# A change to a kernel

A Trainium2 kernel in raw Bass. Each change is traced through the code before it is run; then its result is given, and at the end why.

## The inputs

From the reference program:

~~~python
D_MODEL = 1024
BATCH = 1
SEQ = 512
DEPTH = 1
CONV_WIDTH = D_MODEL // 2
CONV_KERNEL = 31
N_HEADS = 8
HEAD_DIM = 64
ATT_WIDTH = N_HEADS * HEAD_DIM
N_BRANCH = 2
D_FF = -(-8 * D_MODEL // (3 * 256)) * 256
IN_COLS = 2 * CONV_WIDTH + 3 * ATT_WIDTH + N_BRANCH * D_MODEL
Q_BLOCK = 128
EPS = 1e-6
FOX_HEADS = 8
FOX_WIDTH = FOX_HEADS * HEAD_DIM
DIFF_HEADS = 4
DIFF_QK_DIM = 64
DIFF_V_DIM = 2 * DIFF_QK_DIM
DIFF_WIDTH = DIFF_HEADS * DIFF_V_DIM
MIX_WIDTH = FOX_WIDTH + DIFF_WIDTH
D_FF_2 = ((8 * D_MODEL + 767) // 768) * 256
BLOCK_Q = 128
NEG_INF = -1e30
SPLIT_SIZES = (
    FOX_WIDTH,
    FOX_WIDTH,
    FOX_WIDTH,
    FOX_HEADS,
    2 * DIFF_HEADS * DIFF_QK_DIM,
    2 * DIFF_HEADS * DIFF_QK_DIM,
    DIFF_WIDTH,
)
IN_WIDTH = sum(SPLIT_SIZES)
_drawn_inputs = setup_inputs
def setup_inputs(seed=0):
    out = dict(first_inputs(seed))
    for name, value in second_inputs(seed + 1).items():
        if name != "x":
            out[name + "_2"] = value
    return out
def setup_inputs(seed=0):
    import zlib
    import numpy as np
    out = dict(_drawn_inputs(seed))
    spreads = {}
    factors = {'pre_mix_g': 4.247,
     'post_mix_g': 4.002,
     'pre_ffn_g': 4.256,
     'post_ffn_g': 5.415,
     'conv_b': 4.513,
     'conv_ln_g': 7.31,
     'conv_ln_b': 7.859,
     'mix_norm_g_2': 4.346,
     'lambda_q1_2': 200.0,
     'lambda_k1_2': 4.554,
     'lambda_q2_2': 84.72,
     'lambda_k2_2': 23.272,
     'diff_norm_g_2': 24.225,
     'ffn_norm_g_2': 5.349,
     'final_norm_g_2': 23.182}
    for name, (base, spread) in spreads.items():
        noise = np.random.default_rng([zlib.crc32(name.encode()), seed]).standard_normal(out[name].shape)
        drawn = base * np.exp(spread * noise) if base else spread * noise
        out[name] = __import__('jax').numpy.asarray(drawn.astype(out[name].dtype))
    for name, factor in factors.items():
        out[name] = (out[name] * factor).astype(out[name].dtype)
    return out
~~~

## The kernel

This version passes the check below. Parts that the changes do not touch are left out, as marked.

~~~python
from contextlib import ExitStack
import concourse.bass as bass
from concourse import mybir
P = 128
D = 1024
SEQ = 512
KT = D // P
NB = SEQ // P
HEADS = 8
HD = 64
CT = 512 // P
TAPS = 31
PAD = TAPS - 1
FT = 2816 // P
# ... lines 15 to 32 left out
BY_SEVEN = FT - PLAIN
HALF = KT // 2
TOK = SEQ // 2
UNIT_AT, UNIT_W = (1, 3, 5, 0), (2, 2, 2, 1)
UNITS = [(0, 0), (0, 1), (0, 2)]
# ... lines 38 to 40 left out
UNIT_N = {u: n for n, u in enumerate(UNITS)}
COLS, NCOLS = {}, 0
for _name, _w in (("ada_b", 48), ("pre_mix_g", KT), ("post_mix_g", KT), ("pre_ffn_g", KT), ("post_ffn_g", KT),
                  ("mix_norm_g_2", KT), ("ffn_norm_g_2", KT), ("final_norm_g_2", KT), ("conv_w", CT * TAPS),
# ... lines 45 to 47 left out
STREAM = [("glu", 8), ("qk1", 8), ("v1", 4), ("gates", 16), ("merge", 8), ("wo", 8),
          ("ffn_in1", 2 * PLAIN), ("seven1", 4 * BY_SEVEN), ("ffn_out1", 22), ("qk2", 9), ("v2", 4), ("v3", 4),
          ("qk3", 8), ("wout_a", 4), ("wout_b", 4), ("ffn_in2", 2 * PLAIN), ("seven2", 4 * BY_SEVEN),
          ("ffn_out2", 22)]
# ... lines 52 to 74 left out
SLOT, SLOT_FREE, _last = [], [], []
for _p in range(N_PANELS):
    if _p in ASIDE:
        SLOT.append(RING + ASIDE[_p][0])
        SLOT_FREE.append(ASIDE[_p][1])
        continue
    SLOT.append(len(_last) % RING)
# ... lines 82 to 87 stand in the diff
def build(nc, t):
    f32, f32r, bf16, i32 = mybir.dt.float32, mybir.dt.float32r, mybir.dt.bfloat16, mybir.dt.int32
    ACT, ALU, AX = mybir.ActivationFunctionType, mybir.AluOpType, mybir.AxisListType
    ctx = ExitStack()
    with ctx:
        top = [(nc.sbuf_base + 63) // 64 * 64]
        def place(name, shape, dt, at=None):
# ... lines 95 to 102 left out
        K = 1024
# ... lines 104 to 119 left out
        ones_d = place("ones_d", [P, P], f32)
# ... lines 121 to 128 left out
        eps = place("eps", [P, 1], f32)
# ... lines 130 to 136 left out
        sq = [place(f"sq{i}", [P, SEQ], f32) for i in range(2)]
        acc = place("acc", [P, SEQ], f32)
        rstd_at = top[0]
        rstd = place("rstd", [P, SEQ], f32)
# ... lines 141 to 146 left out
        q_both, k_both, k_row = (place(n, [P, SEQ], f32r, at=c_at + 2 * K * i)
                                 for i, n in enumerate(("q_both", "k_both", "k_row")))
# ... lines 149 to 169 left out
        act_f = place("act_f", [P, FT, SEQ], f32, at=A0)
        act_lo = place("act_lo", [P, FT, SEQ], f32r, at=A0)
        act_hi = place("act_hi", [P, FT, SEQ], f32r, at=A0 + 44 * K)
# ... lines 173 to 177 left out
        s_lo = {n: place(f"{n}_lo", [P, HALF, TOK], f32r, at=A0 + (at + 4) * K) for n, at in S_AT.items()}
        s_f = {n: place(f"{n}_f", [P, HALF, TOK], f32, at=A0 + (at + 4) * K) for n, at in S_AT.items()}
        s_f["s3"] = place("s3_f", [P, HALF, TOK], f32, at=A0 + 24 * K)
        s_hi["s3"], s_lo["s3"] = h_hi[:, 0:HALF, TOK:SEQ], h_lo[:, 0:HALF, TOK:SEQ]
# ... lines 182 to 206 left out
        ps = ctx.enter_context(nc.psum_tensor("ps", [P, 8, SEQ], f32))
        def sem(name):
            return ctx.enter_context(nc.semaphore(name))
# ... lines 210 to 214 left out
        cols_in, c_in, x_again, lam_in, out_done = (sem("cols_in"), sem("c_in"), sem("x_again"),
                                                          sem("lam_in"), sem("out_done"))
# ... lines 217 to 220 left out
        sq_ready, sq_used, ms_log, rstd_ready = (sem("sq_ready"), sem("sq_used"), sem("ms_log"),
                                                 sem("rstd_ready"))
# ... lines 223 to 235 left out
        x_add = {n: sem(f"x_add_{n}") for n in ("wout_a", "wout_b", "ffn_out2")}
        out_done_of = {n: sem(f"out_done_{n}") for n in ("ffn_out1", "ffn_out2", "wout_a", "wout_b")}
        silu_of, prod_of, act_hi_of, act_lo_of = (
            {n: sem(f"{what}_{n}") for n in ("ffn_in1", "ffn_in2")} for what in ("silu", "prod", "act_hi", "act_lo"))
# ... lines 240 to 258 left out
                                                       sem("po_ready"))
        flog_b, flog_ln, fc_ready = sem("flog_b"), sem("flog_ln"), sem("fc_ready")
        lam_dot, lam_exp = sem("lam_dot"), sem("lam_exp")
        both_in, row_in = sem("both_in"), sem("row_in")
        twin2_in = [sem(f"twin2_in{i}") for i in range(2)]
        s_last = sem("s_last")
        dn_sq, dn_ms, dn_eps, dn_rstd, dn_o, dn_norm, dn_hi, dn_ready = (
# ... lines 266 to 271 stand in the diff
        QK = [0, 4, 1, 5, 2, 6, 3, 7]
        QK2_AT = [0, 1, 3, 4, 5, 6, 7, 8]
        K3_AT = [8, 9, 10, 11, 4, 5, 6, 7]
        C_BANK = [4, 5]
        QK1_BANK = [0, 1, 2, 3, 4, 5, 6, 7]
        V1_BANK = [3, 4, 5, 6]
        GATE_BANK = [7] * 9 + [0, 1, 2, 7, 0, 1, 2]
        MERGE_BANK = [(5, 6), (1, 2)]
        WO_BANK = [3, 4, 7, 0]
        OUT_BANK = [4, 5, 6, 7, 0, 1, 2, 3]
# ... lines 282 to 285 left out
        MS_BANK = {1: 7, 2: 5, 3: 6, 4: 0, 5: 1, 6: 6, 7: 0}
        CV_MEAN, CV_VAR = 3, 4
        ROW_BANK = [3, 2, 2, 6]
        MEAN_BANK = [6, 6, 2, 6]
        ROOT_2, ODD_2 = 2, 4
        BY_KEY = [(0, 0, 512), (1, 512, 896), (2, 896, 1280)]
        KEY_AT = [0, 512, 896, 1152]
# ... lines 293 to 298 stand in the diff
            return NB * n - max(n - TWIN_FROM, 0)
        def weights_of(n):
            return n + 1 if n < HEADS else HEADS + (n - HEADS) // 2 + 1
        def v_last(name, tt):
            return (v_done[name], tt + 1) if tt < NB - 1 else (panel_used, FIRST[name] + 4)
        def out_last(name, m):
            if m % 4 == 3:
                return panel_used, FIRST[name] + (FT * m + FT - 1) // 8 + 1
# ... lines 307 to 311 left out
        def unit_count(s, j, part):
            return 4 * BY_SEVEN * s + UNIT_N[j, part] + 1
        def unit_part(p):
            s, n = UNIT[p]
            j, part = UNITS[n]
            return quad(j, UNIT_AT[part], UNIT_W[part]), SEQ * UNIT_W[part], 4 * BY_SEVEN * s + 4 * j + part + 1
# ... lines 318 to 323 left out
        TAP_N = {cj: n for n, cj in enumerate(TAP_ORDER)}
# ... lines 325 to 327 left out
        def _(sp):
            sp.dma_start(c_all[0:1, :], t["c"].partition_broadcast(1)).then_inc(c_in, 16)
            for j in range(KT // 2):
                sp.dma_start(x[:, 2 * j:2 * j + 2, :], t["x"][:, 2 * j:2 * j + 2, :]).then_inc(x_pair[j], 16)
            def ada_pair(k):
                if k >= 4:
                    sp.wait_ge(ada_dots_done, 2 * (k - 4) + 2)
                for i in (KT + k, k):
                    sp.dma_start(ada0[:, i, :], t["ada"][i, :, :]).then_inc(ada_in[k % 4], 16)
            sp.dma_start(cols[:], t["cols"]).then_inc(cols_in, 16)
            ada_pair(0)
            def pair_in(s, j):
                if j >= 2:
                    sp.wait_ge(unit_lo, unit_count(s, j - 2, 2))
                elif s == 1:
                    sp.wait_ge(po_done, HEADS + DH)
                else:
                    sp.wait_ge(mg_a, KT)
                for n, at in ((0, 2), (1, 5)):
                    sp.dma_start(quad(j, at, 2), t[("ffn_in1", "ffn_in2")[s]][2 * (PLAIN + j) + n, :, :])\
                        .then_inc(quad_in[j % 2], 16)
            def both_halves(n):
                rows = slice(HD * (n % 2), HD * (n % 2) + HD)
                q_tile, k_tile = (n // 2, 4 + n // 2) if n < HEADS else (8, 4)
                upper, lower = slice(0, HD), slice(HD, P)
                if n == STACKED:
                    sp.wait_ge(lam_dot, 2)
                    sp.wait_ge(lo_of["qk2"], 5)
                else:
                    sp.wait_ge(*(lo_of["qk2"], 8) if n < HEADS else (lo_of["qk3"], 5))
                    sp.wait_ge(s_done, NB * n)
                for to, src, tile in ((k_both[upper, :], m_hi, k_tile), (k_both[lower, :], m_lo, k_tile),
                                      (q_both[upper, :], m_hi, q_tile), (q_both[lower, :], m_hi, q_tile)):
                    sp.dma_start(to.bitcast(f32), src[rows, tile, :].bitcast(f32)).then_inc(both_in, 16)
            for q, (name, i) in enumerate(ITEMS):
# ... lines 363 to 366 left out
                if (name, i) == ("ffn_in1", 1):
                    sp.wait_ge(mg_c, KT)
                    sp.dma_start(x[:], t["x"]).then_inc(x_again, 16)
# ... lines 370 to 374 left out
                if i == 0 and name in ("ffn_out1", "ffn_out2"):
                    for j in range(2, BY_SEVEN):
                        pair_in(int(name == "ffn_out2"), j)
                if 1 <= q < KT:
                    ada_pair(q)
                if q >= RAW:
                    sp.wait_ge(raw_used, q - RAW + 1)
# ... lines 382 to 391 stand in the diff
            nc.gpsimd.memset(ones_v[:], 1.0 / P).then_inc(consts, 1)
            nc.gpsimd.memset(eps[:], EPS).then_inc(consts, 1)
            nc.gpsimd.memset(ident[:], 0.0).then_inc(consts, 1)
            nc.gpsimd.memset(mask_kq[:], NEG).then_inc(consts, 1)
            nc.gpsimd.memset(mask_qk[:], NEG).then_inc(consts, 1)
            nc.gpsimd.memset(tri_f[:], -1.0).then_inc(consts, 1)
# ... lines 398 to 412 left out
            nc.gpsimd.tensor_scalar(mod_b[:], col("ada_b", KT, KT), 1.0, None, ALU.add).then_inc(mod_one, 1)
            pool.wait_ge(mod_one, 1)
            pool.wait_ge(mod_ready, 2)
            for k in range(1, KT):
                pool.wait_ge(ada_dots_done, 2 * k + 1)
                nc.gpsimd.tensor_scalar(gain[:, 0, k:k + 1], mod[:, KT + k:KT + k + 1], mod_b[:, k:k + 1],
                                        col("pre_mix_g", k), ALU.add, ALU.mult).then_inc(mod_ready, 1)
                pool.wait_ge(ada_dots_done, 2 * k + 2)
                nc.gpsimd.tensor_scalar(mod[:, k:k + 1], mod[:, k:k + 1], col("ada_b", k), None, ALU.add)\
                    .then_inc(mod_ready, 1)
            for n, (c, j) in enumerate(SUM_ORDER):
# ... lines 424 to 426 left out
                nc.gpsimd.tensor_tensor(conv[:, c, :], conv[:, c, :], tap_buf[n % 3][:], ALU.add).then_inc(pool_tap, 1)
            pool.wait_ge(x_again, 16)
            for k in range(0, KT, 2):
                pool.wait_ge(yt_ready, k + 1)
                nc.gpsimd.tensor_tensor(x[:, k, :], x[:, k, :], t_buf[k // 2 % 2][:], ALU.add).then_inc(x_even, 1)
            pool.wait_ge(act_lo_of["ffn_in1"], FT)
# ... lines 433 to 439 left out
            for n, off in enumerate((0, 32, 64, 96)):
# ... lines 441 to 447 left out
            for h in range(DH):
                nc.gpsimd.tensor_scalar(slope[:, h, :], ones_d[:], D * 2.0 ** (-8.0 * (h + 1) / DH), None,
# ... lines 450 to 458 left out
            for n in range(STACKED, HEADS):
                rows = slice(HD * (n % 2), HD * (n % 2) + HD)
# ... lines 461 to 476 left out
            for n in range(TWIN_FROM, HEADS + 2 * DH):
                i = (n - HEADS) // 2
                own, other = slice(HD * (n % 2), HD * (n % 2) + HD), slice(HD - HD * (n % 2), P - HD * (n % 2))
# ... lines 480 to 488 left out
        def _(act):
# ... lines 490 to 496 left out
            def prepare(name, i):
                while prepared[0] <= min(FIRST[name] + i + AHEAD, N_PANELS - 1):
                    p = prepared[0]
                    if p in UNIT:
                        src, w, made = unit_part(p)
                        act.wait_ge(t_made, made)
                    else:
                        src, w = raw[AT[p] % RAW][:], PANEL
                        act.wait_ge(raw_full[AT[p] % RAW], 16 * (AT[p] // RAW + 1))
                    if SLOT_FREE[p]:
                        act.wait_ge(panel_used, SLOT_FREE[p])
                    nc.scalar.activation(w_hi[SLOT[p]][:, 0:w], src, ACT.Copy).then_inc(hi_ready, 1)
                    prepared[0] += 1
            def used(name, i):
                act.wait_ge(panel_used, FIRST[name] + i + 1)
            def square(n, buf, src):
                act.wait_ge(sq_used, n - 1 - KT)
                nc.scalar.activation(buf, src, ACT.Square).then_inc(sq_ready, 1)
            def root(n, to=None):
                act.wait_ge(sq_used, KT * (n - 1))
                nc.scalar.activation(rstd[:], ps[:, MS_BANK[n], :], ACT.Ln, bias=eps[:]).then_inc(ms_log, 1)
                act.wait_ge(ms_log, n)
                nc.scalar.activation(rstd[:] if to is None else to, rstd[:], ACT.Exp, scale=-0.5)\
                    .then_inc(rstd_ready, 1)
# ... lines 521 to 551 left out
            for k in range(X_ACT):
                act.wait_ge(x_pair[k // 2], 16)
                nc.scalar.activation(x_sq[k][:], x[:, k, :], ACT.Square).then_inc(x_sq_act, 1)
# ... lines 555 to 557 left out
            nc.scalar.activation(rstd[:], ps[:, MS_BANK[1], :], ACT.Ln, bias=eps[:]).then_inc(ms_log, 1)
            act.wait_ge(ms_log, 1)
            nc.scalar.activation(rstd[:], rstd[:], ACT.Exp, scale=-0.5).then_inc(rstd_ready, 1)
# ... lines 561 to 574 left out
            def first_taps():
                act.wait_ge(u_ready, CT)
                for c in range(2, CT):
                    nc.scalar.activation(conv[:, c, :], u_pad[:, c, 0:SEQ], ACT.Identity,
                                         scale=col("conv_w", c * TAPS), bias=col("conv_b", c)).then_inc(tap_prod, 1)
            def products(n):
                for c, j in SUM_ORDER[tapped[0]:tapped[0] + n]:
                    if tapped[0] >= 3:
                        act.wait_ge(pool_tap, tapped[0] - 2)
                    nc.scalar.activation(tap_buf[tapped[0] % 3][:], u_pad[:, c, j:j + SEQ], ACT.Copy,
                                         scale=col("conv_w", c * TAPS + j)).then_inc(tap_prod, 1)
# ... lines 586 to 593 left out
            def soft(h):
# ... lines 595 to 602 left out
                nc.scalar.activation(sb_e[:], sb_e[:], ACT.Ln, bias=1.0).then_inc(z_exp, 1)
            def weight(h):
# ... lines 605 to 608 left out
                for c, lo, up in BY_KEY:
                    nc.scalar.activation(sb_a[:, lo:up], ps[:, zb + c, 0:up - lo], ACT.Exp).then_inc(a_exp, 1)
# ... lines 611 to 643 left out
            for i in range(KT + 1, 2 * KT):
# ... lines 645 to 648 left out
                if i == 11:
                    for c in range(CT):
# ... lines 651 to 653 left out
                        nc.scalar.activation(sq[c % 2][:], conv[:, c, :], ACT.Square).then_inc(cv_sq, 1)
                if i == 12:
# ... lines 656 to 659 left out
                    nc.scalar.activation(rstd[:], rstd[:], ACT.Exp, scale=-0.5).then_inc(cv_rstd, 1)
# ... lines 661 to 673 left out
            def y_tiles(name, n, banks, y, last):
                for m in range(KT):
                    last(m)
                    if (n - 1) * KT + m >= 2:
                        act.wait_ge(sq_used, (n - 1) * KT + m - 1)
                    nc.scalar.activation(sq[m % 2][:], ps[:, banks(m), :], ACT.Square).then_inc(sq_ready, 1)
# ... lines 680 to 691 left out
            def ffn_in(s):
                name, seven = ("ffn_in1", "ffn_in2")[s], SEVENS[s]
                pairs0, units0 = BY_SEVEN * s, 4 * BY_SEVEN * s
                def split(i):
                    act.wait_ge(prod_of[name], i + 1)
                    nc.scalar.activation(act_hi[:, i, :], act_f[:, i, :], ACT.Copy).then_inc(act_hi_of[name], 1)
# ... lines 698 to 712 left out
                def copy_out(to, bank):
                    nc.scalar.activation(to, ps[:, bank, 0:TOK], ACT.Copy).then_inc(part_out, 1)
# ... lines 715 to 726 left out
                for j in range(BY_SEVEN):
# ... lines 728 to 758 left out
                    nc.scalar.activation(t_buf[j % 2][:, 0:TOK], t_buf[j % 2][:, 0:TOK], ACT.Silu).then_inc(part_silu, 1)
# ... lines 760 to 792 left out
            def flog_parts():
# ... lines 794 to 797 left out
                nc.scalar.activation(t_buf[0][:], t_buf[0][:], ACT.Ln, bias=1.0).then_inc(flog_ln, 1)
# ... lines 799 to 809 left out
            nc.scalar.activation(lam_s[:, 2:4], lam_s[:, 0:2], ACT.Exp).then_inc(lam_exp, 1)
            def exps(n):
                for qb in range(NB):
# ... lines 813 to 821 left out
                    nc.scalar.activation(prob_of(n)[:, Q_AT[qb]:Q_AT[qb] + w], ps[:, bank, at:at + w], ACT.Exp,
                                         bias=stat[:, n % 4, 0, qb:qb + 1],
# ... lines 824 to 832 left out
            prepare("v2", 0)
            exps(0)
            for b in range(1, 4):
                prepare("v2", b)
            v_tiles("v2", v2_hi, V2_BANK)
            prepare("v3", 0)
            exps(1)
            for b in range(1, 4):
                prepare("v3", b)
            v_tiles("v3", v3_hi, V3_BANK)
            prepare("qk3", 0)
            qk3_tile(0)
            for h in range(HEADS):
# ... lines 846 to 848 left out
                if h + 1 < HEADS:
                    prepare("qk3", h + 1)
# ... lines 851 to 859 left out
            def square_head(h):
                act.wait_ge(dn_clamp, h + 1)
                nc.scalar.activation(sq[h % 2][:], t_buf[h % 2][:], ACT.Square).then_inc(dn_sq, 1)
            def root_head(h):
                act.wait_ge(dn_eps, h + 1)
                link(nc.scalar.activation(root_d[h % 2][:], root_d[h % 2][:], ACT.Ln))
                nc.scalar.activation(root_d[h % 2][:], root_d[h % 2][:], ACT.Exp, scale=-0.5).then_inc(dn_rstd, 1)
            def scale_second(h):
                n = HEADS + 2 * h + 1
                act.wait_ge(inverse, 2 * h + 2)
                for qb in range(NB):
                    part = prob_of(n)[:, Q_AT[qb]:Q_AT[qb] + P * (qb + 1)]
                    nc.scalar.activation(part, part, ACT.Copy, scale=stat[:, n % 4, 2, qb:qb + 1]).then_inc(scaled, 1)
            def hi_head(h):
                act.wait_ge(dn_norm, h + 1)
                nc.scalar.activation(m_hi[:, 8 + h, :], o_diff[:, h, :], ACT.Copy, scale=lam_s[:, 6:7])\
                    .then_inc(dn_hi, 1)
            prepare("wout_a", 0)
            exps(HEADS + 2)
            scale_second(0)
            prepare("wout_a", 1)
# ... lines 881 to 884 left out
            for h in range(2):
# ... lines 886 to 890 left out
                prepare("wout_a", h + 2)
# ... lines 892 to 906 left out
            hi_head(3)
            for m in range(KT):
                if m % 2 == 0:
                    prepare("wout_b", m // 2)
                act.wait_ge(x_add["wout_b"], m + 1)
                square(5 * KT + m, sq[m % 2][:], x[:, m, :])
# ... lines 913 to 925 stand in the diff
            def link(ins):
                seq[0] += 1
                ins.then_inc(dve_seq, 1)
                dve.wait_ge(dve_seq, seq[0])
            def feed(name, i, dots=False):
                last = min(FIRST[name] + i + AHEAD, N_PANELS - 1)
                upto = ORDER_AT[last + 1] - 1 if dots else ORDER_AT[last]
                while taken[0] <= upto:
                    kind, q = ORDER[taken[0]]
                    what, j = ITEMS[q] if kind == "item" else (kind, 0)
                    if what == "unit":
                        src, w, _ = unit_part(q)
                        dve.wait_ge(hi_ready, q + 1)
                        nc.vector.tensor_tensor(w_lo[SLOT[q]][:, 0:w], src, w_hi[SLOT[q]][:, 0:w].bitcast(f32),
                                                ALU.subtract).then_inc(unit_lo, 1)
                    elif what == "ada":
                        dve.wait_ge(raw_full[q % RAW], 16 * (q // RAW + 1))
                        nc.vector.scalar_tensor_tensor(out=raw[q % RAW][:], in0=raw[q % RAW][:], scalar=1.0,
                                                       in1=c_all[:], op0=ALU.mult, op1=ALU.mult,
                                                       accum_out=mod[:, j:j + 1]).then_inc(raw_used, 1)
                    else:
                        p = FIRST[what] + j
                        dve.wait_ge(hi_ready, p + 1)
                        nc.vector.tensor_tensor(w_lo[SLOT[p]][:], raw[q % RAW][:], w_hi[SLOT[p]][:].bitcast(f32),
                                                ALU.subtract).then_inc(raw_used, 1)
                    taken[0] += 1
# ... lines 952 to 962 left out
            def normalise(n, n_root, gain_of, shift_of=None, kept=None, between=None):
                def lo(k):
                    dve.wait_ge(th_ready, H_AT[n] + k + 1)
                    if shift_of:
                        nc.vector.scalar_tensor_tensor(out=h_lo[:, k, :], in0=t_buf[k % 2][:], scalar=shift_of(k),
                                                       in1=h_hi[:, k, :].bitcast(f32), op0=ALU.add,
# ... lines 969 to 972 left out
                dve.wait_ge(rstd_ready, n_root)
                for k in range(KT):
# ... lines 975 to 978 left out
                    nc.vector.scalar_tensor_tensor(out=t_buf[k % 2][:], in0=x[:, k, :], scalar=gain_of(k),
                                                   in1=rstd[:], op0=ALU.mult, op1=ALU.mult).then_inc(t_ready, 1)
# ... lines 981 to 985 left out
            def add_unscaled():
                def add(k):
                    dve.wait_ge(yt_ready, KT + k + 1)
                    nc.vector.tensor_tensor(x[:, k, :], x[:, k, :], t_buf[k % 2][:], ALU.add).then_inc(x_ready, 1)
                def scaled(k):
                    if k >= 2:
                        dve.wait_ge(x_ready, KT // 2 + k - 1)
                    nc.vector.scalar_tensor_tensor(out=t_buf[k % 2][:], in0=y_ffn[:, k, :], scalar=gain[:, 3, k:k + 1],
                                                   in1=rstd[:], op0=ALU.mult, op1=ALU.mult).then_inc(yt_ready, 1)
                def lo(k):
                    dve.wait_ge(th_ready, U_AT + k + 1)
                    nc.vector.scalar_tensor_tensor(out=u_lo[k][:], in0=x[:, k, :], scalar=col("mix_norm_g_2", k),
                                                   in1=u_hi[:, k, :].bitcast(f32), op0=ALU.mult, op1=ALU.subtract)\
                        .then_inc(h_ready, 1)
                dve.wait_ge(rstd_ready, 4)
                scaled(0)
                for k in range(KT):
                    add(k)
# ... lines 1004 to 1006 left out
                    if k:
                        add_square(4 * KT + k - 1, opens=k == 1)
                    if k == 3:
                        feed("qk2", UNSCALED - 1 - AHEAD)
            def add_normed_2():
# ... lines 1012 to 1020 left out
                dve.wait_ge(rstd_ready, 2)
                scaled(0)
                scaled(1)
                for k in range(1, KT, 2):
# ... lines 1025 to 1027 left out
                    nc.vector.tensor_tensor(x[:, k, :], x[:, k, :], ps[:, ODD_2, :], ALU.add).then_inc(x_ready, 1)
                    if k + 2 < KT:
                        scaled(k + 2)
            def add_square(n, opens=False):
                dve.wait_ge(sq_ready, n + 1 - KT)
                if n % KT:
                    dve.wait_ge(sq_used, n - KT)
                if opens:
                    nc.vector.tensor_copy(acc[:], sq[n % 2][:]).then_inc(sq_used, 1)
                else:
                    nc.vector.tensor_tensor(acc[:], acc[:], sq[n % 2][:], ALU.add).then_inc(sq_used, 1)
# ... lines 1039 to 1066 left out
            def first_h(k):
# ... lines 1068 to 1070 left out
                nc.vector.scalar_tensor_tensor(out=t_buf[k % 2][:], in0=x[:, k, :], scalar=gain[:, 0, k:k + 1],
                                               in1=rstd[:], op0=ALU.mult, op1=ALU.mult).then_inc(t_ready, 1)
# ... lines 1073 to 1081 left out
            for n, k in enumerate(range(X_ACT + 1, KT)):
                dve.wait_ge(x_sq_dve, KT - X_ACT + n)
                nc.vector.tensor_tensor(x_sq[X_ACT][:], x_sq[X_ACT][:], x_sq[k][:], ALU.add).then_inc(x_sq_dve, 1)
# ... lines 1085 to 1089 left out
            nc.vector.tensor_scalar(gain[:, 0, 0:1], mod[:, KT:KT + 1], mod_b[:, 0:1], col("pre_mix_g"),
                                    ALU.add, ALU.mult).then_inc(mod_ready, 1)
            nc.vector.tensor_scalar(mod[:, 0:1], mod[:, 0:1], col("ada_b"), None, ALU.add).then_inc(mod_ready, 1)
            dve.wait_ge(rstd_ready, 1)
# ... lines 1094 to 1107 left out
            nc.vector.tensor_scalar(negones[:], ones_d[:], -float(D), None, ALU.mult).then_inc(tri_ready, 1)
# ... lines 1109 to 1118 left out
            def softplus(h):
                zb = 3 * (h % 2)
                dve.wait_ge(z_exp, h + 1)
                for c, lo, up in BY_KEY:
                    nc.vector.scalar_tensor_tensor(out=sb_e[:, lo:up], in0=ps[:, zb + c, 0:up - lo], scalar=0.0,
                                                   in1=sb_e[:, lo:up], op0=ALU.max, op1=ALU.add).then_inc(sp_part, 1)
# ... lines 1125 to 1154 left out
            for i in range(KT + 1, 2 * KT):
# ... lines 1156 to 1158 left out
                if i == 11:
                    dve.wait_ge(cv_mean, 1)
                    for c in range(CT):
                        nc.vector.scalar_tensor_tensor(out=conv[:, c, :], in0=ps[:, CV_MEAN, :],
                                                       scalar=-float(D // 512), in1=conv[:, c, :], op0=ALU.mult,
                                                       op1=ALU.add).then_inc(cv_sub, 1)
# ... lines 1165 to 1180 left out
            for m in range(KT):
# ... lines 1182 to 1186 left out
                nc.vector.tensor_tensor(sq[m % 2][:], ps[:, bank_a, :], gate_a[:, m, :], ALU.mult).then_inc(mg_a, 1)
# ... lines 1188 to 1191 left out
                nc.vector.tensor_tensor(t_buf[m % 2][:], t_buf[m % 2][:], sq[m % 2][:], ALU.add).then_inc(mg_sum, 1)
# ... lines 1193 to 1213 left out
            def ffn_in(s):
# ... lines 1215 to 1227 left out
                def first_token_sums():
# ... lines 1229 to 1231 left out
                    nc.vector.tensor_tensor(s_f["s1"][:], a21, a22, ALU.add).then_inc(s_made, 1)
# ... lines 1233 to 1309 left out
                dve.wait_ge(prod_of[name], FT)
# ... lines 1311 to 1331 left out
            def flog_sums():
                dve.wait_ge(panel_used, FIRST["qk2"] + 3)
                nc.vector.tensor_tensor(sq[1][:], ps[:, QK2_BANK[2], :], rstd[:], ALU.mult).then_inc(flog_b, 1)
                dve.wait_ge(flog_b, 1)
                nc.vector.tensor_scalar(fc_f[:], sq[1][:], col("b_forget_2"), None, ALU.add).then_inc(flog_b, 1)
# ... lines 1337 to 1345 left out
                nc.vector.tensor_copy(fc_hl[32:64, :], sq[0][0:32, :]).then_inc(fc_ready, 1)
                nc.vector.tensor_copy(fc_hl[64:96, :], acc[0:32, :]).then_inc(fc_ready, 1)
                nc.vector.tensor_copy(fc_hl[96:128, :], sq[0][0:32, :]).then_inc(fc_ready, 1)
# ... lines 1349 to 1393 left out
            def fox_norm(n):
                dve.wait_ge(s_exp, NB * (n + 1))
                link(nc.vector.reciprocal(stat[:, n % 4, 2, :], stat[:, n % 4, 1, :]))
                for qb in range(NB):
                    part = prob_of(n)[:, Q_AT[qb]:Q_AT[qb] + P * (qb + 1)]
# ... lines 1399 to 1464 left out
            def mean_head(h):
# ... lines 1466 to 1471 left out
                nc.vector.scalar_tensor_tensor(out=root_d[n][:], in0=mean, scalar=EPS, in1=down[n][:],
                                               op0=ALU.add, op1=ALU.mult).then_inc(dn_eps, 1)
# ... lines 1474 to 1491 left out
            def fox_part(m):
                dve.wait_ge(*half_last("wout_a", m))
                nc.vector.tensor_tensor(x[:, m, :], x[:, m, :], ps[:, 7, :], ALU.add).then_inc(x_add["wout_a"], 1)
# ... lines 1495 to 1538 left out
            link(nc.vector.memset(acc[:], 0.0))
            dve.wait_ge(x_add["wout_a"], KT)
            def wout_step(m):
# ... lines 1542 to 1544 left out
                nc.vector.tensor_tensor(x[:, m, :], x[:, m, :], ps[:, WOUT_BANK[m], :], ALU.add)\
                    .then_inc(x_add["wout_b"], 1)
# ... lines 1547 to 1549 left out
            for m in range(1, KT):
                wout_step(m)
                if m < KT - 1:
                    add_square(5 * KT + m - 1)
                if m == 3:
                    first_sums(1, 0)
            feed("wout_b", 3)
# ... lines 1557 to 1574 stand in the diff
                nc.tensor.matmul(out, w[0], v[0], start=start, stop=False, **kw)
                nc.tensor.matmul(out, w[0], v[1], start=False, stop=False, **kw)
                return nc.tensor.matmul(out, w[1], v[0], start=False, stop=stop, **kw)
            def panel(name, i, c0, n=P):
                s = SLOT[FIRST[name] + i]
                return w_hi[s][:, c0:c0 + n], w_lo[s][:, c0:c0 + n]
            def halves_ready(name, i):
                pe.wait_ge(raw_used, AT[FIRST[name] + i] + 1)
            def tile(name, i, bank, moving):
                halves_ready(name, i)
                for k in range(KT):
                    ins = mul(ps[:, bank, :], panel(name, i, P * k), moving(k), k == 0, k == KT - 1)
                ins.then_inc(panel_used, 1)
            def two_tiles(name, ia, ib, banks, moving, ready):
                halves_ready(name, ia)
                halves_ready(name, ib)
                for k in range(KT):
                    pe.wait_ge(*ready(k))
                    for i, bank in zip((ia, ib), banks):
                        ins = mul(ps[:, bank, :], panel(name, i, P * k), moving(k), k == 0, k == KT - 1)
# ... lines 1595 to 1598 left out
            def sum_over_features(n):
                at = KT * (n - 2)
                direct = 2 if n == 6 else 1
                pe.wait_ge(sq_used, at + KT - direct)
                nc.tensor.matmul(ps[:, MS_BANK[n], :], ones_d[:], acc[:], start=True, stop=False)
                for m in range(KT - direct, KT):
                    pe.wait_ge(sq_ready, at + m + 1)
                    nc.tensor.matmul(ps[:, MS_BANK[n], :], ones_d[:], sq[m % 2][:], start=False, stop=m == KT - 1)\
                        .then_inc(sq_used, 1)
            def sum_squares(n):
                for k in range(KT):
                    pe.wait_ge(sq_ready, KT * (n - 2) + k + 1)
                    nc.tensor.matmul(ps[:, MS_BANK[n], :], ones_d[:], sq[k % 2][:], start=k == 0, stop=k == KT - 1)\
                        .then_inc(sq_used, 1)
            def many_tiles(name, many, banks, hi, lo, ready):
                for i in many:
                    halves_ready(name, i)
                for k in range(KT):
                    pe.wait_ge(th_ready, ready + k + 1)
                    for i, bank in zip(many, banks):
                        w = panel(name, i, P * k)
# ... lines 1620 to 1622 left out
                    for i, bank in zip(many, banks):
                        w = panel(name, i, P * k)
# ... lines 1625 to 1627 left out
            def after_sums(n, bank):
                busy(bank, 2)
                pe.wait_ge(ms_log, n)
                busy(bank, 4)
                pe.wait_ge(rstd_ready, n)
                busy(bank, 6)
            def v_product(name, banks, free):
                for b in range(4):
                    halves_ready(name, b)
                    for tt in range(NB):
                        if b == 0:
                            pe.wait_ge(*free(tt))
                        for kk in range(2):
                            k = 2 * b + kk
                            at = slice(P * tt, P * (tt + 1))
                            ins = mul(ps[:, banks[tt], :], (h_hi[:, k, at], h_lo[:, k, at]),
                                      panel(name, b, SEQ * kk, SEQ), k == 0, k == KT - 1)
# ... lines 1645 to 1648 left out
            def busy(bank, n):
                for _ in range(n):
                    nc.tensor.matmul(ps[:, bank, 0:P], ones_d[:], ones_d[:], start=True, stop=True)
# ... lines 1652 to 1654 left out
            for n in range(2):
                busy(6, 2 * n)
                nc.tensor.matmul(ps[:, C_BANK[n], :], ones_d[0:1, :], c_all[0:1, SEQ * n:SEQ * (n + 1)],
                                 start=True, stop=True).then_inc(c_wide, 1)
            busy(6, 4)
            for k in range(X_ACT):
                pe.wait_ge(x_sq_act, k + 1)
                nc.tensor.matmul(ps[:, MS_BANK[1], :], ones_d[:], x_sq[k][:], start=k == 0, stop=False)
            pe.wait_ge(x_sq_dve, 2 * (KT - X_ACT) - 1)
            nc.tensor.matmul(ps[:, MS_BANK[1], :], ones_d[:], x_sq[X_ACT][:], start=False, stop=True).then_inc(x_ms, 1)
            pe.wait_ge(consts, 15)
            busy(6, 8)
            pe.wait_ge(rstd_ready, 1)
# ... lines 1668 to 1694 left out
            free = {"skip_group_check": True}
# ... lines 1696 to 1726 left out
            def weighted_v(v_of, pair, ready):
                for kb in range(NB):
                    w = SEQ - P * kb
                    part = slice(KEY_AT[kb], KEY_AT[kb] + w)
# ... lines 1731 to 1781 left out
            for m in range(KT):
                bank_c, bank_a = MERGE_BANK[m % 2]
                halves_ready("merge", m)
# ... lines 1785 to 1789 left out
                for k in range(CT):
                    mul(ps[:, bank_a, :], panel("merge", m, P * (CT + k)), (qk_hi[:, k, :], qk_lo[:, k, :]),
                        k == 0, k == CT - 1)
                for k in range(CT):
                    if m == 0:
                        pe.wait_ge(cv_ready, k + 1)
                    ins = mul(ps[:, bank_c, :], panel("merge", m, P * k), (cv_hi[:, k, :], cv_lo[:, k, :]),
# ... lines 1797 to 1803 left out
            sum_over_features(2)
            pe.wait_ge(ms_log, 2)
            busy(1, 4)
            pe.wait_ge(rstd_ready, 2)
# ... lines 1808 to 1812 left out
            def ffn_in(s, n):
                name, seven = ("ffn_in1", "ffn_in2")[s], SEVENS[s]
# ... lines 1815 to 1819 left out
                first, second = slice(0, TOK), slice(TOK, SEQ)
# ... lines 1821 to 1830 left out
                def part(out, u, q, moving, opens=True):
                    for k in range(HALF):
                        ins = mul(out, panel(seven, u, SEQ * q + P * k), moving(k), opens and k == 0, k == HALF - 1,
                                  **free)
# ... lines 1835 to 1839 left out
                def last_product(j):
                    u = unit(j, 3)
                    pe.wait_ge(part_out, 4 * (pairs0 + j) + U3_OUT)
                    part(ps[:, banks_of(j)[0], first], u, 0, a22, False).then_inc(panel_used, 1)
                pe.wait_ge(prod_of[name], 2)
                for j in range(BY_SEVEN):
# ... lines 1846 to 1850 left out
                    part(ps[:, bank_a, first], u, 1, a11).then_inc(part_done, 1)
                    if j == 0:
                        pe.wait_ge(s_lo_of, sums0 + 1)
                    part(ps[:, bank_b, first], u, 0, sums("s1")).then_inc(panel_used, 1)
# ... lines 1855 to 1860 left out
                    part(ps[:, bank_a, first], u, 1, sums("s2"), False).then_inc(part_done, 1)
                    if j:
                        pe.wait_ge(part_sum, 3 * (n - 1) + C11)
                    part(ps[:, bank_c, first], u, 0, a12).then_inc(panel_used, 1)
                    u = unit(j, 2)
                    if j == 0:
                        pe.wait_ge(s_lo_of, sums0 + 4)
                    pe.wait_ge(part_out, 4 * n + P5_OUT)
                    part(ps[:, bank_b, first], u, 1, sums("s4"), False).then_inc(part_done, 1)
# ... lines 1870 to 1877 stand in the diff
                            halves_ready(name, i)
                        if m == 0:
                            pe.wait_ge(act_lo_of[ins_name], k + 1)
                        if k == 0:
                            pe.wait_ge(prod_of[ins_name], PLAIN if m < 2 else FT)
                        ins = mul(ps[:, OUT_BANK[m], :], panel(name, i, P * part),
                                  (act_hi[:, k, :], act_lo[:, k, :]), k == 0, k == FT - 1)
                        if part == 7:
                            ins.then_inc(panel_used, 1)
                        elif k == FT - 1:
                            ins.then_inc(out_done_of[name], 1)
            ffn_in(0, H_AT[1])
            ffn_out("ffn_out1", "ffn_in1")
            sum_over_features(4)
            pe.wait_ge(ms_log, 4)
            busy(2, 4)
            pe.wait_ge(rstd_ready, 4)
# ... lines 1895 to 1902 left out
            sum_over_features(5)
# ... lines 1904 to 1910 left out
            def softmax_scores(n, q_tile, k_tile, row_term):
                rows = rows_of(n)
                for qb in range(NB):
# ... lines 1914 to 1916 left out
                    nc.tensor.matmul(ps[:, bank, at + P * qb:at + P * (qb + 1)], ident_b[:], mask_qk[:],
                                     start=at == 0, stop=False, **free)
                if n >= TWIN_FROM:
                    other = rows_of(n + 1)
                    pe.wait_ge(twin2_in[n % 2], 32 * ((n - TWIN_FROM) // 2 + 1))
                    for qb, term in ((3, 0), (0, 0), (0, 1), (0, 2), (0, 3), (3, 1), (1, 0), (1, 1), (3, 2), (1, 2),
# ... lines 1923 to 1925 left out
                        queries = slice(P * qb, P * (qb + 1))
# ... lines 1927 to 1933 left out
                        ins = nc.tensor.matmul(ps[:, bank, at:at + w], query, key, start=False, stop=term == 3, **free)
# ... lines 1935 to 1937 left out
                for qb in range(NB):
                    bank, at = Q_BANK[qb]
                    w = P * (qb + 1)
                    queries = slice(P * qb, P * (qb + 1))
                    out = ps[:, bank, at:at + w]
                    if STACKED <= n <= HEADS:
# ... lines 1944 to 1946 left out
                        nc.tensor.matmul(out, q_both[:, queries], k_both[:, 0:w], start=False, stop=False, **free)
                        nc.tensor.matmul(out, q_row[:, queries], k_row[:, 0:w], start=False, stop=True, **free)\
                            .then_inc(s_done, 1)
                        continue
                    mul(out, (m_hi[rows, q_tile, queries], m_lo[rows, q_tile, queries]),
                        (m_hi[rows, k_tile, 0:w], m_lo[rows, k_tile, 0:w]), False, False, **free)
                    nc.tensor.matmul(out, row_term[0][rows, row_term[1], :], row_term[2][rows, 0:w],
                                     start=False, stop=True, **free).then_inc(s_done, 1)
# ... lines 1955 to 2002 left out
            def mean_square(i):
                pe.wait_ge(dn_sq, i + 1)
                for b in range(NB):
                    ins = nc.tensor.matmul(ps[:, MEAN_BANK[i], b:b + 1], sq[i % 2][:, P * b:P * (b + 1)],
                                           ones_v[:, 0:1], start=True, stop=True)
                ins.then_inc(dn_ms, 1)
            def root_row(i):
                pe.wait_ge(dn_diag, NB * (i + 1))
                pe.wait_ge(pt_ready, HEADS + min(i + 2, DH))
                nc.tensor.matmul(ps[:, ROW_BANK[i], :], ones_d[:], diag[:], start=True, stop=True).then_inc(dn_row, 1)
            def diff_out(i):
# ... lines 2014 to 2019 left out
                cols_ = slice(P * i, P * i + P)
                weighted_v(lambda kb: (v3_hi[:, kb, cols_], v3_lo[:, kb, cols_]), (pt_hi, pt_lo), po_done)
            def fox_part(m, ks=range(CT)):
                if m % 2 == 0:
                    halves_ready("wout_a", m // 2)
                pe.wait_ge(x_add["wout_a"], m) if m else pe.wait_ge(lo_of["qk3"], 8)
                for k in ks:
# ... lines 2027 to 2030 left out
                    ins = mul(ps[:, 7, :], panel("wout_a", m // 2, P * (CT * (m % 2) + k)),
# ... lines 2032 to 2034 left out
            def wout_part(m, k):
                ins = mul(ps[:, WOUT_BANK[m], :], panel("wout_b", m // 2, P * (CT * (m % 2) + k)),
# ... lines 2037 to 2058 left out
            halves_ready("wout_b", 0)
# ... lines 2060 to 2075 left out
            halves_ready("wout_b", 1)
# ... lines 2077 to 2079 left out
            pe.wait_ge(x_add["wout_a"], KT)
# ... lines 2081 to 2085 left out
                    wout_part(m, k)
            for m in range(4, KT):
                halves_ready("wout_b", m // 2)
                if m == 7:
                    pe.wait_ge(x_add["wout_b"], 1)
                for k in range(CT):
                    wout_part(m, k)
# ... lines 2093 to 2100 stand in the diff
    from concourse import mybir as mb
    from concourse.bass_utils import run_bass_kernel_spmd
    g = {n: np.asarray(a) for n, a in inputs.items()}
    def by_tile(w):
        w = w.reshape(w.shape[0] // P, P, -1, P).transpose(2, 0, 1, 3).reshape(-1, 8, P, P)
        return w.transpose(0, 2, 1, 3).reshape(-1, P, PANEL)
    def pairs(a, b):
# ... lines 2108 to 2112 left out
    dff = FT * P
# ... lines 2114 to 2120 left out
    for name in ("pre_mix_g", "post_mix_g", "pre_ffn_g", "post_ffn_g", "mix_norm_g_2", "ffn_norm_g_2",
                 "final_norm_g_2", "conv_b", "conv_ln_g", "conv_ln_b", "diff_norm_g_2"):
# ... lines 2123 to 2125 left out
    arrays = {
# ... lines 2127 to 2145 left out
        "ffn_in2": pairs(g["w_gate_2"][0], g["w_up_2"][0]),
        "ffn_out2": by_tile(g["w_down_2"][0]),
    }
    nc = bacc.Bacc("TRN2", target_bir_lowering=False, num_devices=1)
    feed, t = {}, {}
# ... lines 2151 to 2159 left out
~~~

## The check

Each version is built for the chip and then run in the instruction-level simulator with its race detector on. The run must end, and the outputs must be finite and agree with the reference within bounds. A version can fail by a data race, a semaphore race, a deadlock, NaN or inf, wrong values, a read of memory that it has not written, or a refusal by the build. The simulator fills memory that was never written with NaN and refuses most reads of bytes that still belong to an earlier tile.

## Change 1, to the kernel above

~~~diff
--- before.py
+++ after.py
@@ -82,6 +82,7 @@
     SLOT_FREE.append(_last[-RING] + 1 if len(_last) >= RING else 0)
     _last.append(_p)
 UNSCALED = 5
+END_AT = 6
 U_TILES = [i for i in range(UNSCALED) if i != 2]
 QK2_OUT = [0, 1, 5, 6, 7, 3, 4, 8]
 assert ITEMS[-1] == ("ffn_out2", 21) and sum(n == "ada" for n, _ in ITEMS) == 48 - FIRST_ADA
@@ -266,6 +267,7 @@
             sem("dn_sq"), sem("dn_ms"), sem("dn_eps"), sem("dn_rstd"), sem("dn_o"), sem("dn_norm"), sem("dn_hi"),
             sem("dn_ready"))
         dn_diag, dn_row = sem("dn_diag"), sem("dn_row")
+        end_done = sem("end_done")
         dn_clamp, inverse, scaled, out_ready = sem("dn_clamp"), sem("inverse"), sem("scaled"), sem("out_ready")
         def col(name, i=0, n=1):
             return cols[:, COLS[name] + i:COLS[name] + i + n]
@@ -293,6 +295,8 @@
         KEY_BANK = [(0, 0), (1, 0), (2, 0), (2, 2 * P)]
         Q_AT = [0, 128, 384, 768]
         Q_BANK = [(0, 0), (0, 128), (1, 0), (2, 0)]
+        HALVES = slice(0, TOK), slice(TOK, SEQ)
+        END_BANK = OUT_BANK[KT - 1], OUT_BANK[0]
         def prob_of(n):
             return prob_f[n % 2] if n < HEADS else prob_d[n % 4]
         def maps_before(n):
@@ -382,10 +386,11 @@
                 sp.dma_start(raw[q % RAW][:], t[name][i, :, :]).then_inc(raw_full[q % RAW], 16)
                 if q == 8:
                     sp.dma_start(lam4[:], t["lam"].partition_broadcast(P)).then_inc(lam_in, 16)
-            for k in range(KT):
-                sp.wait_ge(out_ready, k + 1)
-                sp.dma_start(t["out"][:, k, :], x[:, k, :]).then_inc(out_done, 16)
-            sp.wait_ge(out_done, 16 * KT)
+            for n, part in enumerate(HALVES):
+                for k in range(KT):
+                    sp.wait_ge(out_ready, KT * n + k + 1)
+                    sp.dma_start(t["out"][:, k, part], x[:, k, part]).then_inc(out_done, 16)
+            sp.wait_ge(out_done, 2 * 16 * KT)
         @block.gpsimd
         def _(pool):
             nc.gpsimd.memset(ones_d[:], 1.0 / D).then_inc(consts, 1)
@@ -913,13 +918,22 @@
             root(6)
             h_halves(3, keep=True)
             ffn_in(1)
-            for m in range(KT):
+            for m in range(KT - 1):
                 for i in range(22 * m // 8, 22 * (m + 1) // 8):
                     prepare("ffn_out2", i)
                 act.wait_ge(x_add["ffn_out2"], m + 1)
                 square(6 * KT + m, sq[m % 2][:], x[:, m, :])
+            for i in range(22 * (KT - 1) // 8, 22):
+                prepare("ffn_out2", i)
             tables(LN_EXP_TABLES)
-            root(7)
+            for n, part in enumerate(HALVES):
+                act.wait_ge(x_add["ffn_out2"], KT + n)
+                act.wait_ge(sq_used, 5 * KT + KT - 2)
+                nc.scalar.activation(sq[1][:, part], x[:, KT - 1, part], ACT.Square).then_inc(sq_ready, 1)
+                act.wait_ge(sq_used, 5 * KT + KT + n)
+                nc.scalar.activation(rstd[:, part], ps[:, MS_BANK[7], part], ACT.Ln, bias=eps[:]).then_inc(ms_log, 1)
+                act.wait_ge(ms_log, 7 + n)
+                nc.scalar.activation(rstd[:, part], rstd[:, part], ACT.Exp, scale=-0.5).then_inc(rstd_ready, 1)
         @block.vector
         def _(dve):
             seq, taken, fed = [0], [0], [0]
@@ -1557,18 +1571,24 @@
             second_sums(1, 0)
             normalise(3, 6, lambda k: col("ffn_norm_g_2", k), kept=1)
             ffn_in(1)
-            for m in range(KT):
+            for m in range(KT - 1):
                 for i in range(22 * m // 8, 22 * (m + 1) // 8):
                     feed("ffn_out2", i)
                 dve.wait_ge(*out_last("ffn_out2", m))
                 nc.vector.tensor_tensor(x[:, m, :], x[:, m, :], ps[:, OUT_BANK[m], :], ALU.add)\
                     .then_inc(x_add["ffn_out2"], 1)
-                if m < KT - 1:
-                    add_square(6 * KT + m)
-            dve.wait_ge(rstd_ready, 7)
-            for k in range(KT):
-                nc.vector.scalar_tensor_tensor(out=x[:, k, :], in0=x[:, k, :], scalar=col("final_norm_g_2", k),
-                                               in1=rstd[:], op0=ALU.mult, op1=ALU.mult).then_inc(out_ready, 1)
+                add_square(6 * KT + m)
+            for i in range(22 * (KT - 1) // 8, 22):
+                feed("ffn_out2", i)
+            for n, part in enumerate(HALVES):
+                dve.wait_ge(end_done, n + 1)
+                nc.vector.tensor_tensor(x[:, KT - 1, part], x[:, KT - 1, part], ps[:, END_BANK[n], part], ALU.add)\
+                    .then_inc(x_add["ffn_out2"], 1)
+                dve.wait_ge(rstd_ready, 7 + n)
+                for k in range(KT):
+                    nc.vector.scalar_tensor_tensor(out=x[:, k, part], in0=x[:, k, part],
+                                                   scalar=col("final_norm_g_2", k), in1=rstd[:, part], op0=ALU.mult,
+                                                   op1=ALU.mult).then_inc(out_ready, 1)
         @block.tensor
         def _(pe):
             def mul(out, w, v, start, stop, **kw):
@@ -1870,8 +1890,8 @@
                     pe.wait_ge(part_out, 4 * n + U2_OUT)
                     part(ps[:, bank_a, first], u, 0, s3, False).then_inc(panel_used, 1)
                 last_product(BY_SEVEN - 1)
-            def ffn_out(name, ins_name):
-                for m in range(KT):
+            def ffn_out(name, ins_name, tiles=KT):
+                for m in range(tiles):
                     for k in range(FT):
                         i, part = (FT * m + k) // 8, (FT * m + k) % 8
                         if part == 0 or k == 0:
@@ -2093,8 +2113,26 @@
             sum_over_features(6)
             after_sums(6, 2)
             ffn_in(1, H_AT[3])
-            ffn_out("ffn_out2", "ffn_in2")
-            sum_over_features(7)
+            ffn_out("ffn_out2", "ffn_in2", KT - 1)
+            def end_sum(n):
+                part = HALVES[n]
+                pe.wait_ge(sq_used, 5 * KT + KT - 1)
+                nc.tensor.matmul(ps[:, MS_BANK[7], part], ones_d[:], acc[:, part], start=True, stop=False, **free)
+                pe.wait_ge(sq_ready, 5 * KT + KT + n)
+                nc.tensor.matmul(ps[:, MS_BANK[7], part], ones_d[:], sq[1][:, part], start=False, stop=True, **free)\
+                    .then_inc(sq_used, 1)
+            pe.wait_ge(x_add["ffn_out2"], 1)
+            for n, part in enumerate(HALVES):
+                for k in range(FT):
+                    i, at = (FT * (KT - 1) + k) // 8, (FT * (KT - 1) + k) % 8
+                    if at == 0 or k == 0:
+                        halves_ready("ffn_out2", i)
+                    if n == 1 and k == END_AT:
+                        end_sum(0)
+                    ins = mul(ps[:, END_BANK[n], part], panel("ffn_out2", i, P * at),
+                              (act_hi[:, k, part], act_lo[:, k, part]), k == 0, k == FT - 1, **free)
+                ins.then_inc(end_done, 1)
+            end_sum(1)
 def kernel(**inputs):
     import numpy as np
     import concourse.bacc as bacc
~~~

### Trace

1. Hunks in order.
- `END_AT = 6`: a constant. `end_done`: a new semaphore.
- `HALVES` = columns 0:256 and 256:512. `END_BANK` = (`OUT_BANK[7]`, `OUT_BANK[0]`) = (3, 4).
- SP: 16 output DMAs, each one feature tile and one half; final wait 256.
- ACT: the square loop covers m = 0..6, then come prepares 19..21, the table switch, and Square, Ln and Exp per half on `sq[1]`, bank `MS_BANK[7]` = 0 and `rstd`.
- DVE: the add loop covers m = 0..6, then feeds 19..21, then per half an add into `x[:, 7, part]` and eight scalings.
- PE: `ffn_out(..., KT - 1)`, then the last tile by halves into banks 3 and 4, with `end_sum(0)` inside the second half and `end_sum(1)` at the end.

2. Names. `HALVES` and `END_BANK` are set after `OUT_BANK`, in the scope of `build`. `free` is set in the PE function before `end_sum`, and `mul` passes `**kw` through to all three matmuls. The first block's call `ffn_out("ffn_out1", "ffn_in1")` keeps `tiles=KT`. The new semaphore is one of many; the total cannot be formed from the printed lines.

3. Are the `sq_used` numbers right? `add_square(48 + m)` waits `sq_ready` 41 + m and, for m > 0, `sq_used` 40 + m. Its increments take `sq_used` to 41 at m = 0, 44 at m = 3 and 47 at m = 6. `end_sum(n)` waits `5*8+8-1` = 47, so `acc` is complete. Its second matmul takes `sq_used` to 48 and then 49. ACT waits 48 + n before Ln. Only the PE raises it past 47, and only after seeing 47, so no DVE increment can stand in for a PE one.

4. May `sq[1]` be overwritten? Its previous content is the m = 5 square, consumed when `sq_used` reaches 46. ACT waits `5*KT+KT-2` = 46. Square of half 0 raises `sq_ready` to 48 and half 1 to 49; the PE waits 48 + n. Half 1's Square writes columns 256:512, while the PE's read for half 0 is of 0:256: disjoint bytes.

5. `x_add["ffn_out2"]`: seven increments in the loop, then 8 and 9. ACT waits `KT + n` = 8, 9. `ms_log` and `rstd_ready` previously ended at 7 by `root(7)`; now they reach 7 and 8, and the waits are 7 + n. All agree.

6. Is there a circular wait? The PE finishes half 0 and raises `end_done` to 1. DVE adds and gives `x_add` 8. ACT squares and gives `sq_ready` 48. The PE, at n = 1, k = 6, runs `end_sum(0)` and gives `sq_used` 48. ACT makes `rstd`, DVE scales eight tiles and then waits `end_done` 2. The PE reaches that without needing DVE again. DVE gives `x_add` 9, ACT 49, the PE closes, `rstd_ready` goes to 8. The chain ends.

7. Panels. The last tile covers products 154..175, panels 19 (k = 0..5), 20 (6..13) and 21 (14..21). The old loop raised `panel_used` at k = 5, 13 and 21; the new one never does. Who waits for those? `out_last("ffn_out2", 7)` is replaced by `end_done`. `SLOT_FREE` concerns later panels, and none follow 21. Panels 19..21 must be resident together, since half 1 rereads panel 19. Panel 21's slot depends on panel 21 − RING; the value of RING is in omitted lines. `many_tiles` calls `halves_ready` for every tile of its list before any product, so several panels are resident at once; at least three slots are assumed here. Panel 18 ends at product 151, inside m = 6, and keeps its increment.

8. Bank 3: is it free? Old m = 7 waited `prod_of` FT at k = 0; that wait still runs at m = 2 of the shortened loop, earlier on the same queue. Bank 4 held tile 0. DVE's read of it raises `x_add` to 1, and `pe.wait_ge(x_add["ffn_out2"], 1)` stands before the new loops. Bank 0 held tile 4; DVE read it before `add_square(54)`, which gave 47. Closed.

9. Accumulation bits. Each of banks 3 and 4 holds one group. In bank 0, `end_sum(1)` starts with `start=True`, and the Trainium skill's page on PSUM says such a matmul clears the bits of the whole bank, not the data. Half 0 was already complete, so its sums stand. `end_sum(0)` interrupts the open group in bank 4, but works in bank 0, so that group's bits stay.

10. Bank collisions. While DVE reads bank 3, the PE writes bank 4 and then bank 0: apart. ACT's Ln of half 0 reads bank 0, columns 0:256, after 48. The first matmul of `end_sum(1)` writes bank 0, columns 256:512, waiting only for 47. Is it ordered after the Ln? No semaphore does that; only its second matmul is, through `sq_ready` 49. The skill's PSUM page guards by bank × quadrant, so this is a formal gap. The bytes are disjoint. In time, 16 × 3 = 48 matmuls of 256 columns stand between: at least 48 × 107 ns, about 5 µs, against about 0.4 µs for an Ln of 256 columns. A same-cycle collision is not expected. The kernel's `softmax_scores` also raises `s_done` after each query block, with blocks 0 and 1 both in bank 0; its readers' exact waits are omitted, so this is only a hint of tolerance.

11. DVE neighbours. The add into `x[:, 7, part]` is followed by scalings that wait `rstd_ready` 7 + n. That value needs ACT's Square, which waited for this add, so the read of tile 7 is ordered. Scaling half 0 leaves columns 256:512 unnormalised until the second pass, and the second add touches only those. `rstd` halves are disjoint: ACT writes the second half while DVE may read the first.

12. Output. `out_ready` counts 1..8 and 9..16; SP waits `8n + k + 1`. The 16 DMAs times 16 make 256 = `2 * 16 * KT`. The only wait on `out_done` is for the full total, so shared increments cannot mislead. Each DMA reads a finished half.

13. ACT order. `tables(LN_EXP_TABLES)` now precedes Square. The skill's ScalarE page lists cheap functions as filler in every set and gives square the 1-ULP budget of that class. The kernel's squares before `root(6)` also run beside its Ln and Exp, with no `tables` call between. `tables` itself is omitted.

14. Weighing. Counts, buffers and the chain close. The riskiest access is the first matmul of `end_sum(1)` against the Ln of half 0 in bank 0. No semaphore line closes it, only disjoint columns and a 5 µs gap; a bank-wide ordering check would report it as a race. The PE's write of bank 4 is closed by the `x_add` wait for 1. The forecast is that the version will pass, with a data race as the main alternative.

Verdict before the run: it passes the check (chance of passing: 75 in 100).

### Result

The version failed with a data race.

~~~text
PsumBankConflict: PSUM bank conflict (core 0): PE WRITE(ps) and the earlier Activation READ(ps) both use PSUM bank 0, partitions 0-31, and nothing orders them: the earlier instruction is Activation instruction #1089 and engine PE is only synchronized with Activation instructions through #1088.
Prior Instruction I-3730 : ACT Activation wait:S[sq_used]>=48 out=[dt.float32@rstd_98_set:[[512, 128], [1, 256]]] in=[dt.float32@ps_set:[[4096, 128], [1, 256]], dt.float32@eps_81_set:[[1, 128], [1, 1]], 1, 0] func=ActivationFunctionType.Ln  update:S[ms_log]++1
Current Instruction I-15330 :  PE Matmult wait:S[sq_used]>=47 out=[dt.float32@ps_set+256:[[4096, 128], [1, 256]]] in=[dt.float32@acc_97_set+256:[[512, 128], [1, 256]], dt.float32@ones_d_72_set:[[128, 128], [1, 128]]] start_tensor_calc=True stop_tensor_calc=False tile_size=(128, 128) tile_position=(0, 0) 
~~~

## Trying a fix

Step 10 names this fault. Activation #1089, waiting `sq_used` 48, is the Ln of half 0; PE I-15330, waiting 47, opens `end_sum(1)`. Both use bank 0. That matmul must wait for the Ln's own `ms_log` increment to 7: `6 + n` at n = 1, already satisfied at n = 0.

~~~diff
--- before.py
+++ after.py
@@ -2118,4 +2118,5 @@
                 part = HALVES[n]
                 pe.wait_ge(sq_used, 5 * KT + KT - 1)
+                pe.wait_ge(ms_log, 6 + n)
                 nc.tensor.matmul(ps[:, MS_BANK[7], part], ones_d[:], acc[:, part], start=True, stop=False, **free)
                 pe.wait_ge(sq_ready, 5 * KT + KT + n)
~~~

The Ln of half 0 raises `ms_log` to 7 and needs only `sq_used` 48 from `end_sum(0)`, so the new wait closes no circle. The increment to 8 follows `sq_used` 49, hence follows the wait. Bank 0 is then ordered in both directions. The remaining risk is a fault in the second half's closing steps, after the reported matmul; the printed counts agree there, so passing is likely. Chance of passing: 90 in 100.

The patched version passed the check.

The run confirms that this one wait removes the reported conflict and that the check finds no second fault behind it; the patched version was not run on a chip. The patch cures the fault. It gives up the freedom to start `end_sum(1)`'s opening matmul beside the Ln; the halves stay. "That matmul must wait" on `ms_log` is too strong: moving the wait for `sq_ready` 49 above that matmul would also order it, because ACT waits for `ms_log` 7 before the Square that raises it.

## Why change 1 failed

The check requires an order between two engines' PSUM accesses by bank and partitions, not by bytes. The rule is that of the Trainium skill's PSUM page, which guards by bank × quadrant. Before the change `sum_over_features(7)` finished the bank before `root(7)` read it, and no PE write followed.

A chip errs only if the accesses overlap in time. The 48 matmuls between make that look unlikely, but no line enforced it.

The trace in hindsight. Step 10 found the exact pair and both wait values, then let it go: "The bytes are disjoint", and "A same-cycle collision is not expected". The PSUM page says that different addresses in one bank × quadrant still collide, and the check runs with a race detector on; the result counts this unordered pair as a data race. A time estimate orders nothing.

The same step took `softmax_scores` as "a hint of tolerance". Neither the readers' full waits nor any unordered access is printed there, so it supported nothing.

Step 14 repeated that "No semaphore line closes it" and that a bank-wide check would report a race, yet forecast a pass. The test was available before the run: list what the PE waits for between `end_sum(0)` and the first matmul of `end_sum(1)`, and see that none of it follows the Ln. The patched version adds such a wait. The counts in steps 3 and 5 hold.

To carry over. When two engines use different columns of one PSUM bank, as here where ScalarE reads one half of a result and TensorE makes the other, check that the later access, here the second group's first matmul, is ordered after the earlier one, or that the two use different banks or different 32-partition quadrants. Disjoint columns and a long time gap are not an order.
